# A change to a kernel

A Trainium2 kernel in raw Bass. Each change is traced through the code before it is run; then its result is given, and at the end why.

## The inputs

From the reference program:

~~~python
D_MODEL = 1024
BATCH = 1
SEQ = 256
DEPTH = 1
D_MIX = D_MODEL
ATTN_WIDTH = D_MIX // 2
CONV_WIDTH = D_MIX - ATTN_WIDTH
N_HEADS = 8
HEAD_DIM = ATTN_WIDTH // N_HEADS
CONV_KERNEL = 31
MOBA_BLOCK = 256
MOBA_TOPK = 3
Q_CHUNK = 64
ROPE_THETA = 10000.0
D_FF = -(-8 * D_MODEL // (3 * 256)) * 256
EPS = 1e-6
D_IN = 3 * ATTN_WIDTH + 2 * CONV_WIDTH
DEPTH_2 = 2
CHUNK = 64
Q_BLOCK = 128
N_MIXERS = 2
N_HEADS_2 = 16
HEAD_DIM_2 = 64
D_ATT = N_HEADS_2 * HEAD_DIM_2
SSM_GROUP = 16
D_SSM = D_MODEL
N_GROUPS = D_SSM // SSM_GROUP
STATE = 64
_FF_RAW = -(-8 * D_MODEL // 3)
D_FF_2 = -(-_FF_RAW // 256) * 256
N_FOX = (DEPTH_2 + 1) // 2
N_S5 = DEPTH_2 // 2
DT_MIN = 1e-3
DT_MAX = 1e-1
_drawn_inputs = setup_inputs
def setup_inputs(seed=0):
    out = dict(first_inputs(seed))
    for name, value in second_inputs(seed + 1).items():
        if name != "x":
            out[name + "_2"] = value
    return out
def setup_inputs(seed=0):
    import zlib
    import numpy as np
    out = dict(_drawn_inputs(seed))
    spreads = {}
    factors = {'norm1_g': 3.243,
     'glu_b': 3.31,
     'q_norm_g': 8.0,
     'k_norm_g': 8.0,
     'conv_ln_g': 3.288,
     'conv_ln_b': 3.356,
     'norm2_g': 2.704,
     'fox_q_gain_2': 4.9,
     'fox_k_gain_2': 4.862,
     's5_lam_re_2': 200.0,
     'mix_post_gain_2': 12.055,
     'ffn_pre_gain_2': 7.476,
     'ffn_post_gain_2': 42.208,
     's5_log_dt_2': 54.784,
     's5_lam_im_2': 50.032,
     's5_b_re_2': 64.0,
     's5_b_im_2': 64.0,
     's5_c_re_2': 64.0,
     's5_c_im_2': 64.0}
    for name, (base, spread) in spreads.items():
        noise = np.random.default_rng([zlib.crc32(name.encode()), seed]).standard_normal(out[name].shape)
        drawn = base * np.exp(spread * noise) if base else spread * noise
        out[name] = jnp.asarray(drawn.astype(out[name].dtype))
    for name, factor in factors.items():
        out[name] = (out[name] * factor).astype(out[name].dtype)
    return out
~~~

## The kernel

This version passes the check below. Parts that the changes do not touch are left out, as marked.

~~~python
import math
from contextlib import ExitStack
import numpy as np
import concourse.bass as bass
from concourse import mybir
F32 = mybir.dt.float32
F32R = mybir.dt.float32r
BF16 = mybir.dt.bfloat16
ACT = mybir.ActivationFunctionType
ALU = mybir.AluOpType
AX = mybir.AxisListType
P = 128
TOK = 256
# ... lines 14 to 27 left out
WARM = 17
VCOLS = 80
NG = 64
SC = 16
T = 8
NCH = TOK // T
GB = 4
NBLK = NG // GB
# ... lines 36 to 41 left out
class Program:
# ... lines 43 to 47 left out
    KINDS = {
# ... lines 49 to 57 left out
        "first": (("o1", "f1", "o2", "f2", "o3", "f3"), 1),
# ... lines 59 to 77 left out
    def sem(self, name):
        shared, _ = self.resolve(name)
        if shared not in self.sems:
            self.sems[shared] = self.ctx.enter_context(self.nc.semaphore(shared))
        return self.sems[shared]
    def past(self, name, value):
        return self.sem(name), self.resolve(name)[1] + value
    def plan_units(self):
        io = self.io
        self.units = []
        self.first = {}
# ... lines 89 to 124 left out
        feature_pairs("glu", io["s5_w_glu_2"][0], 0, 4)
        k_pairs("o3", io["s5_w_out_2"][0], 4)
        ffn("f3", io["ffn_w_gate_2"][1], io["ffn_w_up_2"][1], io["ffn_w_down_2"][1])
    def place(self):
# ... lines 129 to 131 left out
        def at(name, shape, dt, offset):
            return nc.alloc_sbuf_tensor_at(name, shape, dt, offset=offset)
        def fixed(name, shape, dt):
            nonlocal cur
            t = at(name, shape, dt, cur)
            self.where[name] = cur
            cur += (int(np.prod(shape[1:])) * (2 if dt == BF16 else 4) + 31) // 32 * 32
            return t
        self.where = {}
# ... lines 141 to 143 left out
        self.actL = fixed("actL", [P, KT, TOK], F32R)
        self.wraw = fixed("wraw", [P, RAW, UNIT], F32)
# ... lines 146 to 164 left out
        self.rx = at("rx", [P, 16], F32, self.where["rsk"])
        self.cosT = fixed("cosT", [P, NG], F32)
        self.sinT = fixed("sinT", [P, NG], F32)
        self.magT = fixed("magT", [P, NG], F32)
        self.qkg = fixed("qkg", [P, 4, HD], F32)
        self.nmax, self.rsum, self.rinv = (fixed(n, [P, RT, H2], F32) for n in ("nmax", "rsum", "rinv"))
        R0 = cur
        class Pen:
            def __init__(s, base, top=end):
                s.cur, s.top = base, top
            def __call__(s, name, shape, dt=F32):
                t = at(name, shape, dt, s.cur)
                self.where[name] = s.cur
# ... lines 178 to 185 left out
        self.Bri = pen("Bri", [P, 2, NG, SC])
        self.C12 = pen("C12", [P, 2, NG, SC])
        self.C1, self.C2 = self.C12[:, 0], self.C12[:, 1]
        self.F1, self.F2 = pen("F1", [P, NG, T + 1]), pen("F2", [P, NG, T + 1])
        self.G1, self.G2 = pen("G1", [P, NG, T]), pen("G2", [P, NG, T])
        pen = Pen(W0)
        self.rtb = pen("rtb", [P, 2, GB, T, SC])
        self.ob = pen("ob", [P, 2, GB, T + 1, SC])
        self.otmp = pen("otmp", [P, GB, T + 1, SC])
# ... lines 195 to 197 left out
        self.AR, self.AI = pen("AR", [P, NG, T + 1]), pen("AI", [P, NG, T + 1])
        self.ZR, self.ZI = pen("ZR", [P, NG, T]), pen("ZI", [P, NG, T])
        self.atmp, self.atmp2 = pen("atmp", [P, NG, T]), pen("atmp2", [P, NG, T])
        pen = Pen(self.where["postgain0"], self.where["postgain0"] + 8192)
        self.lamdt = pen("s5_lamdt", [P, 3, NG])
        self.small = {n: self.lamdt[:, i] for i, n in enumerate(("LR", "LI", "ldt"))}
        self.small |= {n: pen("s5_" + n, [P, NG]) for n in
                      ("dt lr th k t thr ab sh tt lrc lrb eb r1 r2 den rden em ar ai nre zr zi "
                       "m1").split()}
        pen = Pen(R0, P0)
# ... lines 208 to 216 left out
        self.dtaps = [at(f"dtaps{i}", [P, 2 * TAPG, P], F32, self.where[n]) for i, n in enumerate(("nat", "rtb"))]
        self.sq1 = at("sq1", [P, RT, AW], F32, self.where["csig"])
        self.csq = at("csq", [P, 4, TOK], F32, self.where["csig"])
        self.rope = at("rope", [P, RT, 2, HD], F32, self.where["pt1"] + 2048)
        self.diag = at("diag", [P, 2 * P], F32, self.where["p1"])
        self.csum = at("csum", [P, TOK], F32, self.where["pt1"])
        self.rtmp = at("rtmp", [P, AW], F32, self.where["p1"])
        self.rtmp2 = at("rtmp2", [P, AW], F32, self.where["pt1"])
        pen = Pen(R0, P0)
        self.gH, self.gL = pen("gH", [P, FT, TOK], F32R), pen("gL", [P, FT, TOK], F32R)
        self.sg = pen("sg", [P, 2 * TOK])
        self.prod = pen("prod", [P, 2 * TOK])
        pen = Pen(R0)
        AUG = HD + 2
        self.qa, self.ka = pen("qa", [P, RT, H2, AUG]), pen("ka", [P, RT, H2, AUG])
        self.va = pen("va", [P, RT, D])
        self.ga = pen("ga", [P, RT, D])
        self.qt2, self.kt2 = pen("qt2", [AUG, H2, TOK]), pen("kt2", [AUG, H2, TOK])
        self.p2, self.pt2 = pen("p2", [P, 2, 384]), pen("pt2", [P, 2, 384])
        self.sq2 = pen("sq2", [P, RT, 512])
        self.wf = pen("wf", [P, KT, H2])
        self.wfH, self.wfL = pen("wfH", [P, KT, H2], F32R), pen("wfL", [P, KT, H2], F32R)
        self.fb = pen("fb", [P, H2])
        self.fl = pen("fl", [P, 4, RT, H2])
        self.fT = at("fT", [H2, TOK], F32, self.where["p2"])
        pen = Pen(R0)
        self.RTab = pen("RTab", [P, NG, P])
        self.OTab = pen("OTab", [P, NG, P])
        self.Uall = pen("Uall", [P, 16, 4, NCH])
        self.CT, self.ST = pen("CT", [P, NG, NCH]), pen("ST", [P, NG, NCH])
        d0 = pen.cur
# ... lines 248 to 254 stand in the diff
        self.V = at("Vst", [P, 4, 512], F32, self.where["actL"])
        self.W = at("Wst", [P, 4, 512], F32, self.where["actH"])
# ... lines 257 to 262 stand in the diff
        self.ps = ctx.enter_context(nc.psum_tensor("ps", [P, 8, 512], F32))
        dr = lambda n, s: nc.dram_tensor(n, s, F32, kind="Internal").ap()
        self.Rd, self.Od = dr("R_dram", [P, NG, P]), dr("O_dram", [P, NG, P])
        self.Kd = dr("K_dram", [P, NBLK, 2 * P])
        self.Td = dr("T_dram", [P, NG, P])
        s = self.sem
        self.landed = [s(f"raw_landed{i}") for i in range(RAW)]
        self.hi_done, self.lo_done, self.used = s("hi_done"), s("lo_done"), s("unit_used")
    def load_unit(self, sp, n0, view, it=0):
        n = n0 + 4 * it
        if n0 >= RAW:
            sp.wait_ge(self.lo_done, n - RAW + 1)
# ... lines 275 to 280 stand in the diff
        if n0 >= RING:
            act.wait_ge(self.used, n - RING + 1)
        act.activation(self.whi[:, n0 % RING, :], self.wraw[:, n0 % RAW, :], ACT.Copy).then_inc(self.hi_done, 1)
    def split_low(self, dve, n0, it=0):
        n = n0 + 4 * it
        dve.wait_ge(self.hi_done, n + 1)
        dve.tensor_tensor(self.wlo[:, n0 % RING, :], self.wraw[:, n0 % RAW, :],
                          self.whi[:, n0 % RING, :].bitcast(F32), ALU.subtract).then_inc(self.lo_done, 1)
    def load_first(self, sp, view):
        for k in range(4):
            done = self.landed[0] if k == 3 else self.sem(f"first_landed{k}")
            sp.dma_start(self.wraw[:, 0, 512 * k:512 * k + 512], view[:, k, :]).then_inc(done, 16)
    def high_piece(self, act, n, i, count, ready, value):
        cols = slice(i * UNIT // count, (i + 1) * UNIT // count)
        done = self.hi_done if i == count - 1 else self.sem(f"unit{n}_high")
        act.wait_ge(ready, value)
        act.activation(self.whi[:, n, cols], self.wraw[:, n, cols], ACT.Copy).then_inc(done, 1)
    def low_piece(self, dve, n, i, count):
        cols = slice(i * UNIT // count, (i + 1) * UNIT // count)
        done = self.lo_done if i == count - 1 else self.sem(f"unit{n}_low")
        if i == count - 1:
            dve.wait_ge(self.hi_done, n + 1)
        else:
            dve.wait_ge(self.sem(f"unit{n}_high"), i + 1)
        dve.tensor_tensor(self.wlo[:, n, cols], self.wraw[:, n, cols], self.whi[:, n, cols].bitcast(F32),
                          ALU.subtract).then_inc(done, 1)
    def mm_features(self, pe, n0, bank, it=0, ready=None, order=range(KT), middle=None, late=None):
        pe.wait_ge(self.lo_done, n0 + 4 * it + 1)
        s = n0 % RING
        for f in range(2):
            out = self.ps[:, bank, f * TOK:(f + 1) * TOK]
            for i, k in enumerate(order):
                if late and f == 0 and i in late:
                    late[i]()
                if ready is not None and f == 0:
                    pe.wait_ge(*self.past(ready, i + 1))
# ... lines 317 to 319 left out
                pe.matmul(out, wh, self.actL[:, k, :], start=False, stop=False)
# ... lines 321 to 324 left out
    def mm_quarter(self, pe, n0, banks, half, k, ready=None, low=None):
        if low is not None:
            pe.wait_ge(*low)
        elif k == 0:
            pe.wait_ge(self.lo_done, n0 + 1)
        s = n0 % RING
        ka = 4 * half + k
        if ready is not None:
            pe.wait_ge(*self.past(ready, ka + 1))
        wh, wl = self.whi[:, s, k * 512:(k + 1) * 512], self.wlo[:, s, k * 512:(k + 1) * 512]
        for r in range(RT):
            out = self.ps[:, banks[r], :]
            xh, xl = self.actH[:, ka, r * P:(r + 1) * P], self.actL[:, ka, r * P:(r + 1) * P]
# ... lines 338 to 342 left out
    def mm_half_k(self, pe, n0, banks, half, ready=None, late=None):
        for k in range(4):
            if late and k in late:
                late[k]()
            self.mm_quarter(pe, n0, banks, half, k, ready)
    def mm_k_pair(self, pe, n0, base, xh, xl, k0, kn, waits=(), step=1, first=None, middle=None):
        pe.wait_ge(self.lo_done, n0 + 1)
# ... lines 350 to 374 left out
    def keep_warm(self, pe, bank, count=WARM):
        for _ in range(count):
            pe.matmul(self.ps[:, bank, :].rearrange("p (a b) -> p a b", a=4), self.identb[:],
                      self.identb[:].unsqueeze(1).to_broadcast([P, 4, P]), start=True, stop=True)
# ... lines 379 to 403 left out
    def pe_turn_plain(self, pe, st, ready, banks, warm=(4, 8)):
# ... lines 405 to 417 left out
        for c, kts in ((1, (0, 1, 2, 3)), (2, (6, 7))):
            pe.wait_ge(*self.past(ready, c))
# ... lines 420 to 422 left out
        pe.wait_ge(*self.past(ready, 3))
        for kt in range(4):
            one(kt, 1)
        pe.wait_ge(*self.past(ready, 4))
# ... lines 427 to 446 left out
    def dve_turn(self, dve, st, banks, n=KT, gain=None, between=None):
        for kt in range(n):
# ... lines 449 to 452 left out
            if gain is None:
                i = dve.tensor_tensor(self.actL[:, kt, :], self.tp_spot(kt, banks), hi, ALU.subtract)
            else:
                i = dve.scalar_tensor_tensor(self.actL[:, kt, :], self.tp_spot(kt, banks),
                                             self.vec[:, gain + kt:gain + kt + 1], hi, ALU.mult, ALU.subtract)
            i.then_inc(self.sem(st + "_act_ready"), 1)
    def act_squares(self, act, st, src, r, *ready):
        act.wait_ge(*ready)
# ... lines 461 to 468 left out
    def act_pre_squares(self, act, st, ready):
        for r in range(RT):
            self.act_squares(act, st, self.x[:, r, :], r, *self.past(ready, 2 * r + 2))
    def pool_rstd(self, pool, st, mean_of, ready, cols=None, out=None):
        for i, c in enumerate((slice(0, 1), slice(1, 2)) if cols is None else (slice(0, cols),)):
            rs = (out or self.rs)[:, c]
            pool.wait_ge(*self.past(ready, i + 1))
# ... lines 476 to 506 left out
    def pe_pair(self, pe, st, n0, a, f0, it=0, f_step=0, ready=None, late=None):
# ... lines 508 to 510 left out
        self.mm_features(pe, n0, a, it, ready, late=late)
# ... lines 512 to 514 left out
    def act_pair(self, act, st, n0, a, f0, it=0, f_step=0):
        f = f0 + f_step * it
        self.split_high(act, n0 + 2, it)
# ... lines 518 to 521 left out
        self.split_high(act, n0 + 3, it)
# ... lines 523 to 577 left out
    def expand_kernel(self, act, t):
        act.dma_start(self.Td[SC * t:SC * t + SC].rearrange("c (b i) w -> c b i w", i=GB),
                      self.Kd.rearrange("(i h c) b w -> h c b i w", i=GB, h=2)[
                          1, :, :, :, P - SC * t:2 * P - SC * t]).then_inc(self.sem("t_expanded"), 16)
    def act_ffn(self, act, st, a, prep=False):
# ... lines 583 to 586 left out
        for i in range(FT // 2):
            if n + i + 2 < len(self.units) and i < FT // 2 - 1:
                self.split_high(act, n + i + 2)
# ... lines 590 to 598 left out
    def pool_prep(self, pool, b0, it=0, step=0):
        b = b0 + step * it
        half = b0 // 2 + it if step else b0 // 2
        done = self.sem("prep_pool")
        s = b0 % 2
        if b0 > 1:
            pool.wait_ge(*self.past("prep_kmul", b - 1))
            pool.wait_ge(*self.past(f"prep_stored{s}", 48 * half + 1))
        g = bass.ds(GB * b, GB) if step else slice(GB * b, GB * b + GB)
        def times(out, f, w, n):
            return pool.tensor_tensor(out, f[:, g, :].unsqueeze(3).to_broadcast([P, GB, n, SC]),
                                      w[:, g, :].unsqueeze(2).to_broadcast([P, GB, n, SC]), ALU.mult)
# ... lines 611 to 638 left out
    def act_prep(self, act, a, b0, it=0, step=0):
        b = b0 + step * it
        half = b0 // 2 + it if step else b0 // 2
        s = b0 % 2
        act.wait_ge(*self.past("prep_turned", b + 1))
        act.wait_ge(*self.past(f"prep_stored{s}", 48 * half + 1))
# ... lines 645 to 655 left out
        act.dma_start(self.Od[:, g, :].rearrange("p g (t c) -> p g t c", c=SC),
# ... lines 657 to 725 left out
    def pe_heads(self, pe, st, src, heads, ready, value, banks, first_fill, between=None):
        pe.wait_ge(*self.past(ready, value))
# ... lines 728 to 750 left out
        self.eng, self.sem, self.n = eng, sem, 0
    def step(self, ins):
        ins.then_inc(self.sem, 1)
        self.n += 1
        return self.n
    def wait(self, n=None):
# ... lines 757 to 767 left out
        c.step(pool.affine_select(out=t, in_=t, compare_op=op, fill=fill, base=base,
                                  pattern=[[step, t.shape[-1]]], channel_multiplier=mult))
# ... lines 770 to 789 left out
def powers(c, pool, tr, ti, base, tmp1, tmp2, count):
# ... lines 791 to 796 left out
    while n < count - 1:
        k = min(n, count - 1 - n)
        b = [t[:, :, n:n + 1].to_broadcast([P, NG, k]) for t in (tr, ti)]
# ... lines 800 to 808 left out
def pool_s5_scalars(m, c, pool):
# ... lines 810 to 820 left out
    for i, part in enumerate((PI_A, PI_B, PI_C)):
# ... lines 822 to 859 left out
def pool_s5_powers(m, c, pool):
    powers(c, pool, m.AR, m.AI, (m.small["ar"][:], m.small["ai"][:]), m.atmp, m.atmp2, T + 1)
    z = [m.small[n][:].unsqueeze(2).to_broadcast([P, NG, T]) for n in ("zr", "zi")]
    cmul(c, pool, (m.ZR[:], m.ZI[:]), (m.AR[:, :, 0:T], m.AI[:, :, 0:T]), z, (m.atmp[:], m.atmp2[:]))
    pool.memset(m.zero1[:], 0.0).then_inc(m.sem("powers"), 1)
def s5_power_tables(m):
    up, dn = slice(0, 64), slice(64, 128)
    rev = slice(T - 1, None, -1)
    parts = []
    for out, top, sign_t, bottom, sign_b, ks in (
            (m.F1, m.AR, 1.0, m.AI, -1.0, slice(0, T + 1)), (m.F2, m.AI, -1.0, m.AR, -1.0, slice(0, T + 1)),
            (m.G1, m.ZR, 1.0, m.ZI, 1.0, rev), (m.G2, m.ZI, -1.0, m.ZR, 1.0, rev)):
        parts += [(out[up, :, :], top[up, :, ks], sign_t), (out[dn, :, :], bottom[dn, :, ks], sign_b)]
    return parts
def pool_s5_phases(m, c, pool):
    t = [m.ctmp1[:].rearrange("p g c -> p (g c)")[:, NG * i:NG * (i + 1)] for i in range(6)]
# ... lines 876 to 890 left out
    powers(c, pool, m.CT, m.ST, (cr, ci), m.ctmp1, m.ctmp2, NCH)
    c(pool.tensor_scalar(m.ST[64:128, :, :], m.ST[64:128, :, :], -1.0, None, ALU.mult))
    c.step(pool.memset(m.D0[:, :, 0:1], 0.0))
    c.step(pool.tensor_copy(m.D0[:, :, 1:NCH], mg.unsqueeze(2).to_broadcast([P, NG, NCH - 1])))
# ... lines 895 to 898 left out
    done = lambda h: 6 + 3 * h // 4 if h <= 8 else 12 + (h - 8) // 2
    return range(done(h), done(h + 1))
def build(nc, io, out):
    with ExitStack() as ctx:
        m = Program(nc, ctx, io)
        sem, ps, first = m.sem, m.ps, m.first
        nmax, rsum, rinv = m.nmax, m.rsum, m.rinv
        block = ctx.enter_context(nc.Block())
        X_IN = io["x"][0]
        @block.sync
        def _(sp):
            for r in range(RT):
                sp.dma_start(m.x[:, r, :], X_IN[r * P:(r + 1) * P, :]).then_inc(sem(f"x_in{r}"), 16)
            def ffn(st, wg, wu):
                n = first[st + ".up"]
                def pair(n0, c, it):
                    for i, w in enumerate((wg, wu)):
                        v = w[:, bass.ds(c, 256)] if it is not None else w[:, c:c + 256]
                        m.load_unit(sp, n0 + i, v.rearrange("(k p) c -> p k c", p=P), 0 if it is None else it)
                pair(n, 0, None)
                with sp.Fori(0, (FP - 1) // 2) as it:
                    for j in range(2):
                        pair(n + 2 + 2 * j, 256 * (1 + j) + 512 * it, it)
                return n + 2 * FP
            n = 0
            starts = {first["f1.up"]: ("f1", io["w_gate"][0], io["w_up"][0]),
                      first["f2.up"]: ("f2", io["ffn_w_gate_2"][0], io["ffn_w_up_2"][0]),
                      first["f3.up"]: ("f3", io["ffn_w_gate_2"][1], io["ffn_w_up_2"][1])}
            while n < len(m.units):
# ... lines 928 to 937 stand in the diff
                        m.load_unit(sp, n, m.units[n][0])
                    if n == 1:
                        sp.dma_start(m.qkg[:].rearrange("p a d -> p (a d)"),
                                     io["head_gains"].to_broadcast([P, 4 * HD])).then_inc(sem("qk_in"), 16)
                        sp.dma_start(m.rope[:], io["rope"]).then_inc(sem("qk_in"), 16)
                    n += 1
            for r in range(RT):
                sp.wait_ge(*m.past("pf1_x_ready", 2 * r + 2))
                sp.dma_start(out[0, r * P:(r + 1) * P, :], m.x[:, r, :]).then_inc(sem("stored"), 16)
            sp.wait_ge(*m.past("stored", 16 * RT))
        @block.gpsimd
        def _(pool):
            c = pool_constants(m, pool)
            m.pool_rstd(pool, "n1", D, "n1_squares")
            pool.wait_ge(*m.past("qk_in", 16 * 2))
            for i in (0, 2):
                c(pool.tensor_scalar(m.qkg[:, i, :], m.qkg[:, i, :], HD ** -0.5, None, ALU.mult))
            for i in range(2):
                for r in range(RT):
                    g = m.qkg[:, i, :]
                    c.step(pool.tensor_tensor(m.ropeg[:, i, r, 0, :], m.rope[:, r, 0, :], g, ALU.mult))
                    for h in range(2):
                        a, b = slice(32 * h, 32 * h + 32), slice(32 - 32 * h, 64 - 32 * h)
                        last = pool.tensor_tensor(m.ropeg[:, i, r, 1, a], m.rope[:, r, 1, a], m.qkg[:, i, b],
                                                  ALU.mult)
                        if (i, r, h) == (1, RT - 1, 1):
                            last.then_inc(sem("rope_ready"), 1)
                        else:
                            c.step(last)
# ... lines 967 to 990 left out
            for i, (t, g) in enumerate(((m.ka, 3), (m.qa, 2), (m.ka, 3), (m.qa, 2))):
# ... lines 992 to 1006 left out
        def _(pe):
            idn = m.ident
            pe.wait_ge(*m.past("consts", 1))
            m.keep_warm(pe, 7, 8)
            late = m.pe_turn_scaled(pe, "n1", (4, 5, 6, 7, 2, 3))
            for k in range(4):
                if k > 1:
                    late(4 + k)
                m.mm_quarter(pe, 0, (0, 1), 0, k, "n1_act_ready", (m.lo_done, 1) if k == 3 else m.past("unit0_low", k + 1))
            for k in range(4):
                m.mm_quarter(pe, 1, (0, 1), 1, k, "n1_act_ready",
                             {0: m.past("unit1_low", 1), 2: (m.lo_done, 2)}.get(k))
# ... lines 1019 to 1030 left out
            pe.wait_ge(*m.past("glu", 4))
# ... lines 1032 to 1061 left out
            m.mm_k_pair(pe, n, 4, m.actH, m.actL, 0, KT, ao)
            second_sums()
            m.mm_k_pair(pe, n + 1, 4, m.actH, m.actL, 2, KT, (("ao_act_ready", 3),), middle=spread_norm)
            m.mm_k_pair(pe, n + 2, 4, m.actH, m.actL, 4, KT, (("conv_low", 1),))
            m.mm_k_pair(pe, n + 3, 4, m.actH, m.actL, 6, KT, (("conv_low", 3),), first="o1_first")
# ... lines 1067 to 1074 left out
            for k in range(KT):
# ... lines 1076 to 1079 left out
                last = pe.matmul(o, m.wfH[:, k, :], m.actL[:, k, :], start=False, stop=(k == KT - 1))
# ... lines 1081 to 1127 left out
            m.keep_warm(pe, 2, 12)
            m.pe_turn(pe, "fo", (0, 1, 2, 3))
            for i in range(4):
                m.mm_k_pair(pe, first["o2"] + i, 4, m.actH, m.actL, 2 * i, KT,
                            (("fo_act_ready", 2 * i + 1),), first="o2_first" if i == 3 else None)
            late = m.pe_turn_plain(pe, "f2", "pm0_x_ready", (0, 1, 2, 3, 6, 7))
            m.pe_ffn(pe, "f2", 4, late)
            late = m.pe_turn_plain(pe, "s", "pf0_x_ready", (4, 5, 6, 7, 2, 3))
            for i in range(4):
                m.mm_features(pe, first["s"] + i, i, ready="s_act_ready" if i == 0 else None,
                              late=late if i == 0 else None)
                if i == 1:
                    m.pe_spread(pe, "s", 4)
            pe.wait_ge(*m.past("ut", 4))
            for h in range(2):
                for t in range(T):
                    i = T * h + t
                    last = pe.transpose(ps[:, 4 + i // 4, (i % 4) * P:(i % 4 + 1) * P],
                                        m.uT[:, h, t, :, :].rearrange("p j c -> p (j c)"), idn[:])
                    if i % 4 == 3:
                        last.then_inc(sem("u_chunked"), 1)
            for q in range(16):
                if q % 8 == 0:
                    pe.wait_ge(*m.past("ur_a", q // 8 + 1))
                    pe.wait_ge(*m.past("ur_d", q // 8 + 1))
                last = pe.transpose(ps[:, q // 4, (q % 4) * P:(q % 4 + 1) * P],
                                    m.Ur[:, q, :, :].rearrange("p t c -> p (t c)"), idn[:])
                if q % 4 == 3:
                    last.then_inc(sem("u_turned"), 1)
# ... lines 1157 to 1175 stand in the diff
            def region(q, j):
                return ps[32 * j:32 * j + 32, q // 4, (q % 4) * P:(q % 4 + 1) * P]
            def from_inputs(b):
                pe.wait_ge(*m.past("turned_in", b + 1))
                pe.matmul(ps[:, b, :].rearrange("p (a c) -> p a c", a=4), m.identb[:],
# ... lines 1181 to 1193 stand in the diff
                for t in range(T):
                    i = T * h + t
# ... lines 1196 to 1212 stand in the diff
            from_states(3)
            turn_outputs(1)
            n = first["glu"]
            pe.wait_ge(m.lo_done, n + 1)
            for i, k in enumerate(Y_ORDER):
                pe.wait_ge(*m.past("yg_act_ready", i + 1))
                for f in range(2):
                    o, c = ps[:, 3 * f, 0:TOK], k * 256 + f * P
                    wh, wl = m.whi[:, n % RING, c:c + P], m.wlo[:, n % RING, c:c + P]
                    pe.matmul(o, wh, m.actH[:, k, :], start=(i == 0), stop=False)
                    pe.matmul(o, wh, m.actL[:, k, :], start=False, stop=False)
                    last = pe.matmul(o, wl, m.actH[:, k, :], start=False, stop=(i == KT - 1))
            last.then_inc(m.used, 1)
            for i in range(1, 4):
                if i == 3:
                    pe.wait_ge(*m.past("glu_sig", 1))
                m.mm_features(pe, n + i, i, order=Y_ORDER)
            for i in range(4):
                m.mm_k_pair(pe, first["o3"] + i, 4, m.yoH, m.yoL, 2 * i, KT, (("yo_low", i + 1),), step=0,
                            first="o3_first" if i == 3 else None)
            late = m.pe_turn_plain(pe, "f3", "pm1_x_ready", (0, 1, 2, 3, 6, 7))
            m.pe_ffn(pe, "f3", 4, late)
        @block.scalar
        def _(act):
            s5 = {k: v[:] for k, v in m.small.items()}
            for t, name in ((m.vectors, "vectors"), (m.lamdt, "lamdt")):
                act.dma_start(t[:], io[name]).then_inc(sem(name + "_in"), 16)
            for r in range(RT):
                m.act_squares(act, "n1", m.x[:, r, :], r, *m.past(f"x_in{r}", 16))
# ... lines 1242 to 1254 left out
            m.split_high(act, 2)
            m.split_high(act, 3)
# ... lines 1257 to 1266 left out
            m.split_high(act, 4)
            act.wait_ge(*m.past("n1_transposed", KT))
            tap_diagonals(0)
            m.split_high(act, 5)
# ... lines 1271 to 1280 left out
            m.split_high(act, 6)
            tap_diagonals(1)
            m.split_high(act, 7)
            tap_diagonals(2)
            m.split_high(act, 8)
# ... lines 1286 to 1290 left out
            m.split_high(act, 9)
            m.act_heads(act, "a1", m.qt, (0, H1), (4, 5), 0)
            m.split_high(act, 10)
# ... lines 1294 to 1298 left out
            m.split_high(act, 11)
# ... lines 1300 to 1309 left out
            m.split_high(act, 12)
# ... lines 1311 to 1314 left out
            for half in range(2):
                act.wait_ge(*m.past("ln_normed", half + 1))
                for j in (2 * half, 2 * half + 1):
                    act.activation(m.csq[:, j, :], m.cacc[:, j, :], ACT.Silu, scale=m.vec[:, LNG + j:LNG + j + 1],
                                   bias=m.vec[:, LNB + j:LNB + j + 1]).then_inc(sem("cv_silu"), 1)
                cv_high(2 * half)
                cv_high(2 * half + 1)
                m.split_high(act, 13 + half)
            m.split_high(act, 15)
# ... lines 1324 to 1336 left out
            m.split_high(act, first["fox"] + 1)
            m.act_turn(act, "fp", (4, 5, 6, 7, 2, 3), gain=MIXPRE, between={6: forget_high})
            m.act_pre_squares(act, "fp", "fp_x_ready")
            m.split_high(act, first["fox"] + 2)
# ... lines 1341 to 1345 left out
            def block_out(i, banks):
                act.wait_ge(m.used, n + 2 * i + 2)
                act.wait_ge(*m.past("fp_rstd", RT))
                half = i // 3 if i < 6 else i - 6
                for r in range(RT):
                    b, rx = ps[:, banks[r], :], m.rx[:, r:r + 1]
                    if i < 6 and i % 3 < 2:
                        t = (m.ka, m.qa)[i % 3]
                        act.activation(t[:, r, 8 * half:8 * half + 8, 0:HD], b.rearrange("p (h d) -> p h d", d=HD),
                                       ACT.Copy, scale=rx).then_inc(sem("fox_out"), 1)
                    else:
                        f, dst = (ACT.Copy, m.va) if i < 6 else (ACT.Sigmoid, m.ga)
                        act.activation(dst[:, r, 512 * half:512 * half + 512], b, f, scale=rx)\
                           .then_inc(sem("fox_out"), 1)
            def block_squares(i):
                if i < 6 and i % 3 < 2:
                    half, t = i // 3, (m.ka, m.qa)[i % 3]
# ... lines 1363 to 1365 left out
                    for r in range(RT):
                        act.wait_ge(*m.past("fox_out", 2 * i + r + 1))
                        act.activation(m.sq2[:, r, :].rearrange("p (h d) -> p h d", d=HD),
                                       t[:, r, 8 * half:8 * half + 8, 0:HD], ACT.Square)\
                           .then_inc(sem(f"blk{blk}_sq"), 1)
            for i in range(3):
                if i > 0:
                    m.split_high(act, n + 2 * i + 2)
                block_out(i, ((0, 1), (4, 5), (6, 7))[i])
                m.split_high(act, n + 2 * i + 3)
# ... lines 1376 to 1378 left out
            for h in range(16):
                m.act_attention(act, "a2", h, m.p2, rsum, nmax, (0, 1))
                for j in units_done(h):
# ... lines 1382 to 1384 left out
                    m.split_high(act, n + j + 2)
                if h % 2 == 0:
                    m.expand_kernel(act, h // 2)
                if h == 7:
                    m.act_heads(act, "a2", m.kt2, (8, 16), (2, 3), 8)
                    m.act_heads(act, "a2", m.qt2, (8, 16), (2, 3), 12)
            m.act_turn(act, "fo", (0, 1, 2, 3))
            n = first["o2"]
            for i in range(3):
                m.split_high(act, n + 2 + i)
            m.act_post_squares(act, "pm0", 4, "o2_first", n + 4)
            m.split_high(act, n + 5)
            act.wait_ge(*m.past("pm0_normed", RT))
            act.dma_start(m.gb[0][:], io["mix_post_gain_2"][1:2, :].to_broadcast([P, D])).then_inc(sem("gain0_in"), 16)
            m.act_turn(act, "f2", (0, 1, 2, 3, 6, 7), gain=FFNPRE)
            m.act_pre_squares(act, "f2", "pm0_x_ready")
            m.act_ffn(act, "f2", 4)
            n = first["s"]
            m.act_post_squares(act, "pf0", 0, "f2_first", n)
            m.split_high(act, n + 1)
            act.dma_start(m.RTab[:], m.Rd).then_inc(sem("r_in"), 16)
            act.dma_start(m.OTab[:], m.Od).then_inc(sem("o_in"), 16)
            act.wait_ge(*m.past("pf0_normed", 2))
            act.dma_start(m.gb[1][:], io["ffn_post_gain_2"][1:2, :].to_broadcast([P, D])).then_inc(sem("gain1_in"), 16)
            m.act_turn(act, "s", (4, 5, 6, 7, 2, 3), gain=MIXPRE + 8)
            m.act_pre_squares(act, "s", "pf0_x_ready")
            def yo_high(i):
                act.wait_ge(*m.past("gated", i + 1))
                act.activation(m.yoH[:, 2 * i:2 * i + 2, :], m.yoT[:, 2 * i:2 * i + 2, :], ACT.Copy)\
                   .then_inc(sem("yo_high"), 1)
            m.split_high(act, n + 2)
# ... lines 1416 to 1422 stand in the diff
                               ps[:, 4 + 2 * h, :].rearrange("p (t q c) -> p t q c", t=4, q=8), ACT.Copy)\
                   .then_inc(sem("ur_a"), 1)
            for b in range(2):
                act.wait_ge(*m.past("u_turned", b + 1))
# ... lines 1427 to 1432 stand in the diff
                for dst, src in ((m.Vc[:, 4 * b:4 * b + 4, :], of), (m.Vs[:, 4 * b:4 * b + 4, 0:64], of[:, :, 64:128]),
                                 (m.Vs[:, 4 * b:4 * b + 4, 64:128], of[:, :, 0:64])):
                    act.activation(dst, src, ACT.Copy).then_inc(sem("vc_a"), 1)
            act.activation(m.nmax[:, 0, 0:1], m.halfpi[:], ACT.Gelu_apprx_tanh)
            for b in range(4):
                act.wait_ge(*m.past("y_done", b + 1))
                act.activation(m.Ysb[:, :, 4 * b:4 * b + 4, :].rearrange("p t q c -> p q t c"),
                               ps[:, b, :].rearrange("p (q t c) -> p q t c", q=4, t=T), ACT.Copy)\
                   .then_inc(sem("y_out_a"), 1)
            for i, kt in enumerate(Y_ORDER + (None,)):
                if kt is not None:
                    act.wait_ge(*m.past("y_sum", i + 1))
                    act.activation(m.ygT[:, kt, :], m.ygT[:, kt, :], ACT.Gelu_apprx_tanh).then_inc(sem("gelu"), 1)
                if i > 0:
                    act.wait_ge(*m.past("gelu", i))
                    act.activation(m.actH[:, Y_ORDER[i - 1], :], m.ygT[:, Y_ORDER[i - 1], :], ACT.Copy)\
                       .then_inc(sem("yg_high_ready"), 1)
            n = first["glu"]
            for i in range(4):
                act.wait_ge(m.used, n + i + 1)
                halves = [ps[:, 0, 0:TOK], ps[:, 3, 0:TOK]] if i == 0 else [ps[:, i, :TOK], ps[:, i, TOK:]]
                act.activation(m.sgT[:, 2 * i, :], halves[0], ACT.Sigmoid)
                act.activation(m.sgT[:, 2 * i + 1, :], halves[1], ACT.Sigmoid)                   .then_inc(sem("glu_sig"), 1)
                m.split_high(act, n + 2 + i)
                if i > 0:
                    yo_high(i - 1)
            yo_high(3)
            n = first["o3"]
            for i in range(1, 4):
                m.split_high(act, n + 1 + i)
            m.act_post_squares(act, "pm1", 4, "o3_first", n + 4)
            m.split_high(act, n + 5)
# ... lines 1465 to 1469 left out
        def _(dve):
# ... lines 1471 to 1483 left out
            def glu(j):
                dve.wait_ge(*m.past("sig", j + 1))
                dve.scalar_tensor_tensor(m.hpad[:, j, TAPS - 1:],
                                         ps[:, U_BANKS[j // 2], (j % 2) * TOK:(j % 2 + 1) * TOK],
                                         m.vec[:, GLUB + j:GLUB + j + 1], m.csig[:, j, :], ALU.add, ALU.mult)\
                   .then_inc(sem("glu"), 1)
# ... lines 1490 to 1493 left out
            def conv(count):
                for _ in range(min(count, len(taps_left))):
# ... lines 1496 to 1498 left out
                    if k == 0:
                        dve.wait_ge(*m.past("glu", j + 1))
# ... lines 1501 to 1547 left out
            for j in range(2):
                glu(j)
            conv(8)
            for j in range(2, 4):
                glu(j)
# ... lines 1553 to 1589 left out
            for half in range(2):
                t = m.cacc[:, 2 * half:2 * half + 2, :]
                dve.tensor_tensor(t, t, ps[:, 3:4, 0:TOK].to_broadcast([P, 2, TOK]), ALU.mult)\
                   .then_inc(sem("ln_normed"), 1)
            for half in range(2):
                for j in (2 * half, 2 * half + 1):
                    dve.wait_ge(*m.past("cv_high", j + 1))
                    dve.tensor_tensor(m.actL[:, 4 + j, :], m.csq[:, j, :], m.actH[:, 4 + j, :].bitcast(F32),
                                      ALU.subtract).then_inc(sem("conv_low"), 1)
                m.split_low(dve, 13 + half)
# ... lines 1600 to 1679 left out
            def half_out(half, banks, done):
                h0 = 8 * half
# ... lines 1682 to 1716 left out
            m.split_low(dve, n + 2)
            dve.wait_ge(*m.past("s_spread_out", 1))
            by_step = m.rdiag[:].rearrange("p r t -> p (r t)").rearrange("p (c t) -> p t c", t=T)
            for i in range(4):
                dve.wait_ge(m.used, n + i + 1)
                dve.tensor_tensor(m.uT[:, :, :, i, :], ps[:, i, :].rearrange("p (h c t) -> p h t c", h=2, t=T),
                                  by_step.unsqueeze(1).to_broadcast([P, 2, T, NCH]), ALU.mult).then_inc(sem("ut"), 1)
                if i in (1, 2):
                    m.split_low(dve, n + 2 + i)
            for h in range(2):
                dve.wait_ge(*m.past("u_chunked", 2 * h + 2))
                dve.tensor_copy(m.Ur[:, 8 * h:8 * h + 8, 4:8, :].rearrange("p q t c -> p t q c"),
                                ps[:, 5 + 2 * h, :].rearrange("p (t q c) -> p t q c", t=4, q=8))\
                   .then_inc(sem("ur_d"), 1)
            for b in range(2, 4):
                dve.wait_ge(*m.past("u_turned", b + 1))
                dve.tensor_copy(m.Uall[:, 4 * b:4 * b + 4, :, :],
                                ps[:, b, :].rearrange("p (q j c) -> p q j c", q=4, j=4)).then_inc(sem("u_out_d"), 1)
            flat = lambda a: a.rearrange("p g c -> p (g c)")
            m.split_low(dve, n + 5)
            dve.wait_ge(*m.past("phases", 1))
            banked = lambda a, b: a.rearrange("p (b g) c -> p b (g c)", b=4)[:, b]
            by_group = lambda a: a.rearrange("p (g c) -> p g c", c=NCH)
            def rotate_and_scan(b):
                dve.wait_ge(*m.past("v_turned", b + 1))
                c.step(dve.tensor_tensor(m.W[:, b, :], ps[:, 4 + b, :], banked(m.ST[:], b), ALU.mult))
                dve.tensor_tensor(m.V[:, b, :], ps[:, b, :], banked(m.CT[:], b), ALU.mult).then_inc(sem("turned_in"), 1)
                c.wait()
                dve.wait_ge(*m.past("turned_in", b + 1))
# ... lines 1746 to 1751 stand in the diff
                c.step(dve.memset(m.X33[:, 16 * b:16 * b + 16, 0:1], 0.0))
                c.step(dve.tensor_tensor(m.V[:, b, :], ps[:, 4 + b, :], banked(m.ST[:], b), ALU.mult))
                c(dve.tensor_tensor(m.W[:, b, :], m.W[:, b, :], banked(m.CT[:], b), ALU.mult))
                dve.tensor_tensor(m.X33[:, 16 * b:16 * b + 16, 1:NCH + 1], by_group(m.W[:, b, :]),
# ... lines 1756 to 1764 stand in the diff
                dve.tensor_tensor(m.actL[:, kt, :], m.ygT[:, kt, :], m.actH[:, kt, :].bitcast(F32), ALU.subtract)\
                   .then_inc(sem("yg_act_ready"), 1)
            for i, kt in enumerate(Y_ORDER):
                j, h = divmod(kt, 2)
                dve.wait_ge(*m.past("y_turned", h + 1))
                yT = ps[:, 4 + 2 * h:6 + 2 * h, :].rearrange("p b (t j c) -> p (b t) j c", t=4, j=4)
                dve.scalar_tensor_tensor(m.ygT[:, kt, :].rearrange("p (c t) -> p t c", t=T), m.uT[:, h, :, j, :],
                                         m.vec[:, SKIP + kt:SKIP + kt + 1], yT[:, :, j, :], ALU.mult, ALU.add)\
                   .then_inc(sem("y_sum"), 1)
                if i > 2:
                    yg_low(i - 3)
            for i in range(5, 8):
                yg_low(i)
            def yo_low(i):
                dve.wait_ge(*m.past("yo_high", i + 1))
                t = slice(2 * i, 2 * i + 2)
                dve.tensor_tensor(m.yoL[:, t, :], m.yoT[:, t, :], m.yoH[:, t, :].bitcast(F32), ALU.subtract)\
                   .then_inc(sem("yo_low"), 1)
            n = first["glu"]
            for i in range(4):
                dve.wait_ge(*m.past("glu_sig", i + 1))
                t = slice(2 * i, 2 * i + 2)
                dve.tensor_tensor(m.yoT[:, t, :], m.ygT[:, t, :], m.sgT[:, t, :], ALU.mult).then_inc(sem("gated"), 1)
                m.split_low(dve, n + 2 + i)
                if i > 0:
                    yo_low(i - 1)
            yo_low(3)
            n = first["o3"]
# ... lines 1793 to 1810 left out
def lay_out(inputs):
# ... lines 1812 to 1820 left out
    arrays["lamdt"] = np.stack([twice(a["s5_lam_re_2"][0].T), twice(a["s5_lam_im_2"][0].T),
                                np.broadcast_to(a["s5_log_dt_2"], (P, NG))], 1)
# ... lines 1823 to 1839 left out
~~~

## The check

Each version is built for the chip and then run in the instruction-level simulator with its race detector on. The run must end, and the outputs must be finite and agree with the reference within bounds. A version can fail by a data race, a semaphore race, a deadlock, NaN or inf, wrong values, a read of memory that it has not written, or a refusal by the build. The simulator fills memory that was never written with NaN and refuses most reads of bytes that still belong to an earlier tile.

## Change 1, to the kernel above

~~~diff
--- before.py
+++ after.py
@@ -248,7 +248,6 @@
         self.D0 = pen("D0", [P, NG, NCH])
         self.X33 = at("X33", [P, NG, NCH + 1], F32, d0)
         self.uT = self.nat[:].rearrange("p h (t j c) -> p h t j c", t=T, j=4)
-        self.TTab = at("TTab", [P, NG, P], F32, R0)
         self.sgT, self.yoT = (at(n, [P, KT, TOK], F32, R0 + 8192 * i) for i, n in enumerate(("sgT", "yoT")))
         self.yoH, self.yoL = (at(n, [P, KT, TOK], F32R, R0 + 8192 * i) for i, n in ((2, "yoH"), (3, "yoL")))
         self.ygT = at("ygT", [P, KT, TOK], F32, self.where["ST"])
@@ -257,6 +256,7 @@
         self.Ur = at("Ur", [P, 16, T, SC], F32, self.where["actL"])
         self.Vc = at("Vc", [P, 16, P], F32, self.where["actH"])
         self.Vs = at("Vs", [P, 16, P], F32, self.where["actL"])
+        self.X2 = at("X2", [P, NG, NCH], F32, self.where["actL"])
         self.Ysb = at("Ysb", [P, T, 16, SC], F32, self.where["Uall"])
         self.ctmp1 = at("ctmp1", [P, NG, 16], F32, self.where["Uall"])
         self.ctmp2 = at("ctmp2", [P, NG, 16], F32, self.where["Uall"] + 4096)
@@ -275,6 +275,13 @@
         k = view.shape[1]
         dst = self.wraw[:, n0 % RAW, :].rearrange("p (k c) -> p k c", k=k)
         sp.dma_start(dst, view).then_inc(self.landed[n0 % RAW], 16)
+    def load_table_half(self, sp, h):
+        slots = self.wraw[:, 2 - 2 * h:4 - 2 * h, :].rearrange("p s (j w) -> p (s j) w", j=2)
+        half = self.Td.rearrange("p (j h q) c -> h p j (q c)", j=4, h=2)[h]
+        sp.dma_start(slots, half).then_inc(self.sem(f"table_in{h}"), 16)
+    def table_block(self, q, j):
+        h, i = q // 8, q % 8
+        return self.wraw[:, 2 - 2 * h + j // 2, ((j % 2) * 8 + i) * P:((j % 2) * 8 + i + 1) * P]
     def split_high(self, act, n0, it=0):
         n = n0 + 4 * it
         act.wait_ge(self.landed[n0 % RAW], 16 * (n0 // RAW + 1) + 16 * it)
@@ -928,10 +935,14 @@
                 if n in starts:
                     n = ffn(*starts[n])
                 else:
-                    if n == first["o3"] + 1:
-                        sp.wait_ge(*m.past("v_done", 4))
+                    if n == first["glu"] + 2:
                         sp.wait_ge(*m.past("t_expanded", 16 * T))
-                        sp.dma_start(m.TTab[:], m.Td).then_inc(sem("t_in"), 16)
+                        for h in range(2):
+                            sp.wait_ge(m.lo_done, n - 2 + 2 * h)
+                            m.load_table_half(sp, h)
+                        sp.wait_ge(*m.past("t_used", 1))
+                    if n == first["o3"]:
+                        sp.wait_ge(*m.past("t_used", 2))
                     if n == 0:
                         m.load_first(sp, m.units[0][0])
                     else:
@@ -1157,19 +1168,27 @@
             pe.wait_ge(*m.past("u_out_a", 2))
             pe.wait_ge(*m.past("u_out_d", 2))
             pe.wait_ge(*m.past("r_in", 16))
-            for q in range(16):
-                for j in range(4):
-                    last = pe.matmul(ps[32 * j:32 * j + 32, 4 + q // 4, (q % 4) * P:(q % 4 + 1) * P],
-                                     m.Uall[:, q, j, :], m.RTab[:, 16 * j + q, :], start=True, stop=True)
-                if q % 4 == 3:
-                    last.then_inc(sem("v_done"), 1)
-            for b in range(4):
+            def inputs_in(b):
+                for q in range(4 * b, 4 * b + 4):
+                    for j in range(4):
+                        last = pe.matmul(ps[32 * j:32 * j + 32, 4 + b, (q % 4) * P:(q % 4 + 1) * P],
+                                         m.Uall[:, q, j, :], m.RTab[:, 16 * j + q, :], start=True, stop=True)
+                last.then_inc(sem("v_done"), 1)
+            def turn_inputs(b):
                 pe.wait_ge(*m.past("vc_a", 3 * b + 3))
                 for q in range(4 * b, 4 * b + 4):
                     cols = slice((q % 4) * P, (q % 4 + 1) * P)
                     pe.transpose(ps[:, b, cols], m.Vc[:, q, :], idn[:])
                     last = pe.transpose(ps[:, 4 + b, cols], m.Vs[:, q, :], idn[:])
                 last.then_inc(sem("v_turned"), 1)
+            inputs_in(0)
+            inputs_in(1)
+            turn_inputs(0)
+            inputs_in(2)
+            turn_inputs(1)
+            inputs_in(3)
+            turn_inputs(2)
+            turn_inputs(3)
             def swap_states(b):
                 pe.wait_ge(*m.past("scanned", b + 1))
                 pe.matmul(ps[:, 4 + b, :], m.swap[:], m.W[:, b, :], start=True, stop=True).then_inc(sem("zs_done"), 1)
@@ -1181,13 +1200,17 @@
                           m.zerob[:].unsqueeze(1).to_broadcast([P, 4, P]), start=True, stop=False)
                 for q in range(4 * b, 4 * b + 4):
                     for j in range(4):
-                        pe.matmul(region(q, j), m.Uall[:, q, j, :], m.TTab[:, 16 * j + q, :], start=False, stop=False)
+                        last = pe.matmul(region(q, j), m.Uall[:, q, j, :], m.table_block(q, j), start=False, stop=False)
+                if b % 2 == 1:
+                    last.then_inc(sem("t_used"), 1)
             def from_states(b):
-                pe.wait_ge(*m.past("states", b + 1))
-                for q in range(4 * b, 4 * b + 4):
-                    for j in range(4):
-                        last = pe.matmul(region(q, j), m.X33[:, 4 * q + j, 0:NCH], m.OTab[:, 16 * j + q, :],
-                                         start=False, stop=q % 4 == 3)
+                parts = ((m.X33, b + 1),) if b < 2 else ((m.X33, 2 * b - 1), (m.X2, 2 * b))
+                for i, (states, ready) in enumerate(parts):
+                    pe.wait_ge(*m.past("states", ready))
+                    for q in range(4 * b, 4 * b + 4):
+                        for j in range(4):
+                            last = pe.matmul(region(q, j), states[:, 4 * q + j, 0:NCH], m.OTab[:, 16 * j + q, :],
+                                             start=False, stop=q % 4 == 3 and i == len(parts) - 1)
                 last.then_inc(sem("y_done"), 1)
             def turn_outputs(h):
                 pe.wait_ge(*m.past("y_out_a", 2 * h + 2))
@@ -1196,17 +1219,18 @@
                     last = pe.transpose(ps[:, 4 + i // 4, (i % 4) * P:(i % 4 + 1) * P],
                                         m.Ysb[:, t, 8 * h:8 * h + 8, :].rearrange("p q c -> p (q c)"), idn[:])
                 last.then_inc(sem("y_turned"), 1)
-            pe.wait_ge(*m.past("turned_in", 1))
-            m.keep_warm(pe, 0, 10)
-            for b in range(3):
-                swap_states(b)
-                m.keep_warm(pe, 0, 8)
-            pe.wait_ge(*m.past("t_in", 16))
+            pe.wait_ge(*m.past("table_in0", 16))
+            from_inputs(0)
+            swap_states(0)
+            from_inputs(1)
+            swap_states(1)
             pe.wait_ge(*m.past("o_in", 16))
-            for b in range(4):
-                from_inputs(b)
             from_states(0)
+            pe.wait_ge(*m.past("table_in1", 16))
+            from_inputs(2)
+            swap_states(2)
             from_states(1)
+            from_inputs(3)
             swap_states(3)
             from_states(2)
             turn_outputs(0)
@@ -1416,7 +1440,6 @@
             m.act_spread(act, "s", 4)
             for i in range(1, 3):
                 m.split_high(act, n + 2 + i)
-            m.split_high(act, n + 5)
             for h in range(2):
                 act.wait_ge(*m.past("u_chunked", 2 * h + 1))
                 act.activation(m.Ur[:, 8 * h:8 * h + 8, 0:4, :].rearrange("p q t c -> p t q c"),
@@ -1427,6 +1450,7 @@
                 act.activation(m.Uall[:, 4 * b:4 * b + 4, :, :],
                                ps[:, b, :].rearrange("p (q j c) -> p q j c", q=4, j=4), ACT.Copy)\
                    .then_inc(sem("u_out_a"), 1)
+            m.split_high(act, n + 5)
             for b in range(4):
                 act.wait_ge(*m.past("v_done", b + 1))
                 of = ps[:, 4 + b, :].rearrange("p (q s) -> p q s", q=4)
@@ -1746,6 +1770,16 @@
                 c(dve.tensor_tensor(m.V[:, b, :], m.V[:, b, :], m.W[:, b, :], ALU.add))
                 dve.tensor_tensor_scan(m.W[:, b, :], banked(m.D0[:], b), m.V[:, b, :], 0.0,
                                        ALU.mult, ALU.add).then_inc(sem("scanned"), 1)
+            def rotate_back_apart(b):
+                dve.wait_ge(*m.past("scanned", min(b + 2, 4)))
+                c.step(dve.memset(m.X33[:, 16 * b:16 * b + 16, 0:1], 0.0))
+                c(dve.memset(m.X2[:, 16 * b:16 * b + 16, 0:1], 0.0))
+                dve.tensor_tensor(m.X33[:, 16 * b:16 * b + 16, 1:NCH + 1], by_group(m.W[:, b, :]),
+                                  by_group(banked(m.CT[:], b)), ALU.mult).then_inc(sem("states"), 1)
+                dve.wait_ge(*m.past("zs_done", b + 1))
+                dve.scalar_tensor_tensor(m.X2[:, 16 * b:16 * b + 16, 1:NCH], by_group(ps[:, 4 + b, :])[:, :, 0:NCH - 1],
+                                         -1.0, m.ST[:, 16 * b:16 * b + 16, 0:NCH - 1], ALU.mult, ALU.mult)\
+                   .then_inc(sem("states"), 1)
             def rotate_back(b):
                 dve.wait_ge(*m.past("zs_done", b + 1))
                 dve.wait_ge(*m.past("scanned", min(b + 2, 4)))
@@ -1756,9 +1790,10 @@
                                   by_group(m.V[:, b, :]), ALU.subtract).then_inc(sem("states"), 1)
             for b in range(4):
                 rotate_and_scan(b)
-                if b > 0:
+                if 0 < b < 3:
                     rotate_back(b - 1)
-            rotate_back(3)
+            rotate_back_apart(2)
+            rotate_back_apart(3)
             def yg_low(i):
                 kt = Y_ORDER[i]
                 dve.wait_ge(*m.past("yg_high_ready", i + 1))
~~~

### Trace

1. The diff in its order:
 - TTab at R0 goes away. X2 [P,64,32] (8192 B) is added at actL.
 - `load_table_half` and `table_block` put the Td table into the wraw slots, with semaphores table_in0 and table_in1.
 - SP: at glu+2 it loads both halves and waits t_used 1; at o3 it waits t_used 2. The `v_done` 4 wait and the t_in load go away.
 - PE: inputs_in and turn_inputs are interleaved (banks 0-7, Uall, RTab, Vc, Vs).
 - PE: from_inputs reads table_block and increments t_used; from_states takes two parts for b = 2, 3.
 - PE: the tail order changes to from_inputs 0, 1, from_states 0, from_inputs 2, from_states 1, from_inputs 3, and so on. The keep_warm calls go away.
 - ACT: `split_high(n + 5)` moves after the Uall copies.
 - DVE: rotate_back_apart serves blocks 2 and 3; states now counts to 6.

2. Slots. Do the table halves land in free raw slots? Units before glu: 10 + 4 + 33 + 16 + 4 + 33 + 4 = 104, from the sizes 2560/256, 1024 and 2816; the plan itself is partly left out, but f1 = 14 agrees with `split_high(act, 13 + half)`. With four raw slots, glu starts in slot 0. At n = 106, h=0 waits lo_done 104 (units 102, 103 split) and fills slots 2, 3. h=1 waits lo_done 106 (units 104, 105) and fills slots 0, 1. Units 106 and 107 follow t_used 1, and unit 108 follows t_used 2. The slot order holds.

3. Layout. Td group 16j+8h+i goes to row j of `p (s j) w`, with w = 1024. That is slot 2-2h+j//2, column (j%2)*1024 + 128i. `table_block` gives `((j % 2) * 8 + i) * P`. For q=9, j=3: slot 1, columns 1152 to 1279, group 57 = 16*3+9. This agrees.

4. Could the moved `split_high(n + 5)` hang the queues? ACT reaches it after u_turned 2. PE needs ur_a and ur_d for that, and both are issued before DVE's `split_low(dve, n + 5)`. SP's lo_done 106 comes later, and PE needs table_in1 only after from_states(0). There is no cycle.

5. PE input phase. inputs_in(b) writes bank 4+b; turn_inputs(b) waits vc_a 3b+3, then writes banks b and 4+b. While PE writes bank 6 in inputs_in(2), ACT may read bank 5 and DVE banks 0 and 4. The banks are distinct, and v_done counts 1 to 4 as ACT expects. Vc and Vs block b share bytes with W and V block b, and DVE writes those after v_turned b+1. No conflict shows.

6. DVE order: scan 0, scan 1, back 0, scan 2, back 1, scan 3, apart 2, apart 3. States are 1, 2, then 3/4, then 5/6. from_states asks 1, 2, (3,4), (5,6). apart(2) needs scanned 4 and zs_done 3; apart(3) needs zs_done 4, and swap_states(3) is issued before from_states(2). Counts and order agree, with no deadlock.

7. Values of the split. The original state is W·CT - zs·ST, shifted by one. X33 receives W·CT and X2 columns 1..31 receive (zs·-1)·ST; both column 0s are zeroed. PE reads columns 0..31 of each. X2 blocks 2 and 3 lie on V blocks 2 and 3, last read by scans 2 and 3, and scanned 4 is waited. X33 block 3 lies over D0, closed by the same wait. The scalar_tensor_tensor has one PSUM input and one SBUF input, which is legal.

8. PSUM accumulation. The zero matmul of from_inputs(b) opens bank b with start=True. Between it and from_states(b), writes go only to other banks or with start=False into the same one. Bank 0 is no longer touched by keep_warm. The sums survive.

9. What does the new tail order do to Uall? Its readers are inputs_in and, in from_inputs, `pe.matmul(region(q, j), m.Uall[:, q, j, :], m.table_block(q, j), ...)`. Another tensor stands on it: `self.Ysb = at("Ysb", [P, T, 16, SC], F32, self.where["Uall"])`, which is 8·16·16·4 = 8192 B against Uall's 16·4·32·4 = 8192 B. The same bytes.
 The writer is ACT: `act.wait_ge(*m.past("y_done", b + 1))`, then an activation into `m.Ysb[:, :, 4 * b:4 * b + 4, :]`.
 Before the change all four from_inputs stood ahead of from_states(0), so y_done 1 implied that every Uall read was over.
 Now PE issues from_inputs(0), from_inputs(1), from_states(0) with y_done 1, and only then waits table_in1 and runs from_inputs(2); from_inputs(3) comes after y_done 2.

10. By bytes: for b=0 ACT writes, for each t, bytes 1024t to 1024t+255. At t=4 that is 4096 to 4351. Uall q=8 occupies 4096 to 4607 and is read by from_inputs(2). At t=6 the write covers 6144 to 6399, inside q=12, which from_inputs(3) reads. Does any wait on ACT hold it back? Between the vc_a copies and Ysb stands only a Gelu on `m.nmax`, with no wait on t_used or turned_in. Does PE wait for y_out_a before from_inputs(2)? No; y_out_a is waited only in turn_outputs. So nothing orders ACT's Ysb write against PE's later Uall reads, on any schedule.

11. The other aliases. sgT and yoT on RTab are written after glu matmuls that PE issues later than its RTab reads. ygT lies on ST: apart(3)'s ST read precedes the ygT write on the same in-order engine, and the Trainium skill describes the stale case only for reads after writes, so this stays a small doubt.

12. Weighing: the slot reuse, table indexing, semaphore counts and state split hold. The certain fault is Ysb written over Uall by ACT once y_done 1 arrives, while PE has yet to read blocks 2 and 3. It would also corrupt values where the write lands first, but the unordered pair itself is what the race detector should report, ahead of any output comparison. The forecast is a data race.

Verdict before the run: it fails with a data race (chance of passing: 4 in 100).

### Result

The version failed with a data race.

~~~text
RaceCondition: Single-core race (core 0)
READ(Uall_163) without proper synchronization with prior op WRITE(Ysb_179) which is Activation instruction #505, but this READ is only synchronized with Activation instructions through #503.
Prior Instruction I-6532 : ACT Activation wait:S[y_done]>=1 out=[dt.float32@Ysb_179_set:[[2048, 128], [16, 4], [256, 8], [1, 16]]] in=[dt.float32@ps_set:[[4096, 128], [1, 512]], 0, 1, 0] func=ActivationFunctionType.Copy  update:S[y_out_a]++1
Current Instruction I-4487 :  PE Matmult out=[dt.float32@ps_set+1024:[[4096, 32], [1, 128]]] in=[dt.float32@wraw_53_set:[[8192, 128], [1, 128]], dt.float32@Uall_163_set+1024:[[2048, 128], [1, 32]]] start_tensor_calc=False stop_tensor_calc=False tile_size=(128, 32) tile_position=(0, 0) 
Prior Instruction Traceback:
  File
~~~

## Trying a fix

Steps 9 and 10 found it. The prior write `Ysb_179` is ACT's copy after `y_done` 1; the current read is PE's `Uall_163` at +1024 elements, byte 4096, hence q=8, j=0 in from_inputs(2). Its t=4 write begins there. RTab's bytes at R0 are dead by then, so Ysb can move there and keep the new order.

~~~diff
--- before.py
+++ after.py
@@ -258,5 +258,5 @@
         self.Vs = at("Vs", [P, 16, P], F32, self.where["actL"])
         self.X2 = at("X2", [P, NG, NCH], F32, self.where["actL"])
-        self.Ysb = at("Ysb", [P, T, 16, SC], F32, self.where["Uall"])
+        self.Ysb = at("Ysb", [P, T, 16, SC], F32, R0)
         self.ctmp1 = at("ctmp1", [P, NG, 16], F32, self.where["Uall"])
         self.ctmp2 = at("ctmp2", [P, NG, 16], F32, self.where["Uall"] + 4096)
~~~

Ysb takes 8192 of RTab's 32768 bytes. PE's last RTab read, in inputs_in(3), precedes y_done 1, which ACT awaits. sgT lies on the same bytes, but ACT writes it only after a unit_used count that PE gives after turn_outputs(1), the last Ysb read. X2 is safe too: yg_low follows y_done 4 through ACT. The remaining risk is an alias in left-out lines or a second fault in the new tail; both look small. Chance of passing: 90 in 100.

The patched version failed with a data race.

~~~text
RaceCondition: Single-core race (core 0)
WRITE(ygT_172) without proper synchronization with prior op READ(ST_165) which is DVE instruction #538, but this WRITE is only synchronized with DVE instructions through #536.
Prior Instruction I-7769 : DVE TensorScalarPtr wait:S[zs_done]>=4 out=[dt.float32@X2_178_set+1537:[[2048, 128], [32, 16], [1, 31]]] in=[dt.float32@ps_set+3584:[[4096, 128], [32, 16], [1, 31]], -1, dt.float32@ST_165_set+1536:[[2048, 128], [32, 16], [1, 31]]] op0=AluOpType.mult reverse0=False op1=AluOpType.mult reverse1=False apply_transpose=False is_tensor_scalar_addr=False is_scalar_tensor_tensor=True is_tensor_tensor_scan=False negate_second_output=False  update:S[states]++1
[cut]
~~~

### A second try, on top of the first

The first cause was right: the Uall/Ysb race is gone, and one it hid now shows. The prior operation, I-7769, waits `zs_done` 4 and reads `ST_165` from +1536 elements, block 3: it is the second product in rotate_back_apart(3). Its write starts at X2 +1537. The unsynchronized write is `ygT_172`, made by DVE's y_sum instruction on ST's bytes; the rest of the message is cut. Step 11 trusted queue order, but the detector asks for a completion wait on instruction #538, and only #536 is covered. In rotate_back the ST read was a `c.step` followed by a waiting `c(...)`; the change's new function increments only states and nothing on DVE waits for it. y_turned 1 follows from_states(2), which awaits only states 4. A DVE wait for states 6 after the last call covers every ST read.

~~~diff
--- before.py
+++ after.py
@@ -1795,4 +1795,5 @@
             rotate_back_apart(2)
             rotate_back_apart(3)
+            dve.wait_ge(*m.past("states", 6))
             def yg_low(i):
                 kt = Y_ORDER[i]
~~~

The states count is 1 and 2 from rotate_back, then two from each rotate_back_apart, so 6 is its final value and no later increment can race with the wait. DVE has already issued all six, and the last needs only zs_done 4, which PE gives before it waits for states 3, so no deadlock arises. One wait covers all eight ygT writes. What remains is a third fault later in the tail, or a bound missed. Chance of passing: 88 in 100.

The patched version passed the check.

The run confirms both edits together: no race is left in either pair, though the patched version was not run on a chip and neither edit was passed alone. Moving `Ysb` cures the first fault and keeps the change's order. The wait for `states` 6 gives the completion wait that the check asks for; no run shows that a chip would go wrong without it. "nothing on DVE waits for it" is too wide: `y_turned` 2 follows PE's wait for states 6, so the h = 1 writes were ordered. "increments only `states`" holds for the two products of the new function; its two memsets go through `c.step` and `c(...)`. That `c(...)` waits is an inference, since its lines are left out. That the `ygT` write in the cut message is the y_sum instruction is inferred too, from the printed waits.

## Why change 1 failed

Two rules decide the case. Engines order each other only through semaphores, as the Trainium skill's overview states, so a count may release a writer only after the last read of the bytes that it will overwrite. Before the change all four `from_inputs` stood ahead of `from_states(0)`, which protected them. The second fault lies within one engine: on DVE the check demands a completion wait or an explicit drain between the last read and a later write of the same bytes, and issue order does not satisfy it. A chip could be harmed by the first fault: block 2 or 3 may multiply output values in place of inputs (not run).

The trace in hindsight. The forecast was right. Steps 9 and 10 decided it, and both hold. Step 2's four raw slots and its 104 units rest partly on left-out lines; the message's `wraw` row of 8192 elements, at 2048 a unit, confirms four slots. Step 11's doubt about `ygT` over `ST` was not the first reported pair, but it was the second: the run after the first repair reported exactly that pair. Step 11 took it for small because both accesses are on one in-order engine, yet the check demands the wait. The patched version supplies it with `states` 6, since the sixth count is raised by the instruction that last reads `ST`.

To carry over. When matmuls are reordered so that an earlier completion count releases another engine, list every tensor placed on the operands still to be read, and check that the releasing semaphore comes after the last of those reads. When a read moves into a new function, check also that a later write of the same bytes on its own engine still has a completion wait or an explicit drain.
